# FFN up-projection: transposes of the first gate block's second token tile moved into the first value group's opening products; two layer-1 mod rates raised

A Trainium2 kernel in Tile, reviewed for correctness before it was run.

## The reference

~~~python
import jax, jax.numpy as jnp
from jax import lax
import numpy as np
D_MODEL = 2048
BATCH = 1
SEQ = 256
DEPTH = 2
CHUNK = 64
N_GROUPS = 4
W_G = D_MODEL // N_GROUPS
D_MIX = N_GROUPS * W_G
GMLP_BLOCK = 128
GMLP_HEADS = 4
GMLP_HEAD_DIM = W_G // GMLP_HEADS
MLA_NOPE = 128
MLA_ROPE = 64
MLA_V = 128
MLA_HEADS = W_G // MLA_V
Q_LORA = 3 * D_MODEL // 16
KV_LORA = D_MODEL // 8
ROPE_THETA = 10000.0
Q_BLOCK = 128
SCONV_K = 3
CONF_K = 31
D_FF = 11 * D_MODEL // 4
FFN_K = 3
LN_EPS = 1e-5
RMS_EPS = 1e-6
ALPHA = (2.0 * DEPTH) ** 0.25
BETA = (8.0 * DEPTH) ** -0.25
IN_WIDTHS = (2 * W_G, Q_LORA, KV_LORA, MLA_ROPE, W_G, W_G, W_G, 2 * W_G)
IN_COLS = sum(IN_WIDTHS)
IN_SPLITS = tuple(sum(IN_WIDTHS[:i + 1]) for i in range(len(IN_WIDTHS) - 1))
kernel_name = "hybrid_headgroup_streaming_encoder"
def layer_norm(x, gain=None, bias=None, eps=LN_EPS):
    xf = x.astype(jnp.float32)
    mu = jnp.mean(xf, axis=-1, keepdims=True)
    var = jnp.mean(jnp.square(xf - mu), axis=-1, keepdims=True)
    y = (xf - mu) * lax.rsqrt(var + eps)
    if gain is not None:
        y = y * gain.astype(jnp.float32) + bias.astype(jnp.float32)
    return y.astype(x.dtype)
def rms_norm(x, gain, eps=RMS_EPS):
    xf = x.astype(jnp.float32)
    y = xf * lax.rsqrt(jnp.mean(jnp.square(xf), axis=-1, keepdims=True) + eps)
    return (y * gain.astype(jnp.float32)).astype(x.dtype)
def causal_dwconv(x, w, b=None):
    k = w.shape[0]
    y = lax.conv_general_dilated(
        x, w[:, None, :].astype(x.dtype), window_strides=(1,), padding=[(k - 1, 0)],
        dimension_numbers=("NWC", "WIO", "NWC"), feature_group_count=x.shape[-1])
    if b is not None:
        y = y + b.astype(x.dtype)
    return y
def apply_rope(x, cos, sin):
    x1, x2 = jnp.split(x, 2, axis=-1)
    return jnp.concatenate([x1 * cos - x2 * sin, x2 * cos + x1 * sin], axis=-1)
def gmlp_mixer(uv, ln_g, ln_b, w_s, b_s):
    z = jax.nn.gelu(uv)
    u, v = jnp.split(z, 2, axis=-1)
    v = layer_norm(v, ln_g, ln_b)
    bn, s, _ = v.shape
    vb = v.reshape(bn, s // GMLP_BLOCK, GMLP_BLOCK, GMLP_HEADS, GMLP_HEAD_DIM)
    cpos = jnp.arange(GMLP_BLOCK) // CHUNK
    mask = cpos[None, :] <= cpos[:, None]
    w = jnp.where(mask[None], w_s, 0.0).astype(v.dtype)
    mixed = jnp.einsum("hij,bnjhd->bnihd", w, vb) + b_s.T.astype(v.dtype)[:, :, None]
    return u * mixed.reshape(bn, s, W_G)
def mla_mixer(q_c, kv_c, k_r, q_norm_g, w_uq, kv_norm_g, w_ukv, cos, sin):
    bn, s, _ = q_c.shape
    q = (rms_norm(q_c, q_norm_g) @ w_uq).reshape(bn, s, MLA_HEADS, MLA_NOPE + MLA_ROPE)
    q_nope, q_rope = q[..., :MLA_NOPE], q[..., MLA_NOPE:]
    q_rope = apply_rope(q_rope, cos[:, None, :], sin[:, None, :])
    kv = (rms_norm(kv_c, kv_norm_g) @ w_ukv).reshape(bn, s, MLA_HEADS, MLA_NOPE + MLA_V)
    k_nope, v = kv[..., :MLA_NOPE], kv[..., MLA_NOPE:]
    k_rope = apply_rope(k_r, cos, sin)
    scale = (MLA_NOPE + MLA_ROPE) ** -0.5
    nqb = s // Q_BLOCK
    qn_b = q_nope.reshape(bn, nqb, Q_BLOCK, MLA_HEADS, MLA_NOPE).transpose(1, 0, 2, 3, 4)
    qr_b = q_rope.reshape(bn, nqb, Q_BLOCK, MLA_HEADS, MLA_ROPE).transpose(1, 0, 2, 3, 4)
    k_chunk = jnp.arange(s) // CHUNK
    qc_b = k_chunk.reshape(nqb, Q_BLOCK)
    def block(args):
        qn, qr, qc = args
        sc = (jnp.einsum("bqhd,bkhd->bhqk", qn, k_nope)
              + jnp.einsum("bqhr,bkr->bhqk", qr, k_rope)).astype(jnp.float32) * scale
        mask = k_chunk[None, :] <= qc[:, None]
        sc = jnp.where(mask[None, None], sc, -jnp.inf)
        p = jax.nn.softmax(sc, axis=-1).astype(v.dtype)
        return jnp.einsum("bhqk,bkhd->bqhd", p, v)
    o = lax.map(block, (qn_b, qr_b, qc_b))
    return o.transpose(1, 0, 2, 3, 4).reshape(bn, s, MLA_HEADS * MLA_V)
def short_conv_mixer(b_gate, c_gate, h, w_conv):
    return b_gate * causal_dwconv(c_gate * h, w_conv)
def conformer_conv(ag, w_dw, b_dw, ln_g, ln_b):
    a, g = jnp.split(ag, 2, axis=-1)
    y = a * jax.nn.sigmoid(g)
    y = causal_dwconv(y, w_dw, b_dw)
    return jax.nn.silu(layer_norm(y, ln_g, ln_b))
def conv_ffn(h, w_up, w_conv, b_conv, w_down):
    up = h @ w_up
    gate, val = jnp.split(up, 2, axis=-1)
    gate = causal_dwconv(gate, w_conv, b_conv)
    return (jax.nn.silu(gate) * val) @ w_down
def setup_inputs(seed: int = 0) -> dict:
    key = jax.random.key(seed)
    ks = jax.random.split(key, 32)
    L = DEPTH
    def nrm(k, shape, scale):
        return jax.random.normal(k, shape, jnp.float32) * scale
    return {
        "x": nrm(ks[0], (BATCH, SEQ, D_MODEL), 1.0),
        "c": nrm(ks[1], (BATCH, D_MODEL), 1.0),
        "w_mod": nrm(ks[2], (L, D_MODEL, 6 * D_MODEL), 0.5 * D_MODEL ** -0.5),
        "b_mod": nrm(ks[3], (L, 6 * D_MODEL), 0.01),
        "w_in": nrm(ks[4], (L, D_MODEL, IN_COLS), D_MODEL ** -0.5),
        "gmlp_ln_g": 1.0 + nrm(ks[5], (L, W_G), 0.02),
        "gmlp_ln_b": nrm(ks[6], (L, W_G), 0.02),
        "gmlp_w_s": nrm(ks[7], (L, GMLP_HEADS, GMLP_BLOCK, GMLP_BLOCK), GMLP_BLOCK ** -0.5),
        "gmlp_b_s": nrm(ks[8], (L, GMLP_HEADS, GMLP_BLOCK), 0.02),
        "mla_q_norm": 1.0 + nrm(ks[9], (L, Q_LORA), 0.02),
        "mla_w_uq": nrm(ks[10], (L, Q_LORA, MLA_HEADS * (MLA_NOPE + MLA_ROPE)), Q_LORA ** -0.5),
        "mla_kv_norm": 1.0 + nrm(ks[11], (L, KV_LORA), 0.02),
        "mla_w_ukv": nrm(ks[12], (L, KV_LORA, MLA_HEADS * (MLA_NOPE + MLA_V)), KV_LORA ** -0.5),
        "sconv_w": nrm(ks[13], (L, SCONV_K, W_G), SCONV_K ** -0.5),
        "conf_w_dw": nrm(ks[14], (L, CONF_K, W_G), CONF_K ** -0.5),
        "conf_b_dw": nrm(ks[15], (L, W_G), 0.02),
        "conf_ln_g": 1.0 + nrm(ks[16], (L, W_G), 0.02),
        "conf_ln_b": nrm(ks[17], (L, W_G), 0.02),
        "w_out": nrm(ks[18], (L, D_MIX, D_MODEL), BETA * D_MIX ** -0.5),
        "post_mix_g": 1.0 + nrm(ks[19], (L, D_MODEL), 0.02),
        "post_mix_b": nrm(ks[20], (L, D_MODEL), 0.02),
        "ffn_w_up": nrm(ks[21], (L, D_MODEL, 2 * D_FF), D_MODEL ** -0.5),
        "ffn_w_conv": nrm(ks[22], (L, FFN_K, D_FF), FFN_K ** -0.5),
        "ffn_b_conv": nrm(ks[23], (L, D_FF), 0.02),
        "ffn_w_down": nrm(ks[24], (L, D_FF, D_MODEL), BETA * D_FF ** -0.5),
        "post_ffn_g": 1.0 + nrm(ks[25], (L, D_MODEL), 0.02),
        "post_ffn_b": nrm(ks[26], (L, D_MODEL), 0.02),
    }
def reference(x, c, w_mod, b_mod, w_in, gmlp_ln_g, gmlp_ln_b, gmlp_w_s, gmlp_b_s,
              mla_q_norm, mla_w_uq, mla_kv_norm, mla_w_ukv, sconv_w, conf_w_dw, conf_b_dw,
              conf_ln_g, conf_ln_b, w_out, post_mix_g, post_mix_b, ffn_w_up, ffn_w_conv,
              ffn_b_conv, ffn_w_down, post_ffn_g, post_ffn_b):
    bn, s, d = x.shape
    pos = jnp.arange(s, dtype=jnp.float32)
    inv_freq = ROPE_THETA ** (-jnp.arange(0, MLA_ROPE, 2, dtype=jnp.float32) / MLA_ROPE)
    ang = pos[:, None] * inv_freq[None, :]
    cos = jnp.cos(ang).astype(x.dtype)
    sin = jnp.sin(ang).astype(x.dtype)
    c_act = jax.nn.silu(c)
    for l in range(DEPTH):
        mod = (c_act @ w_mod[l] + b_mod[l]).reshape(bn, 6, d)
        shift_m, scale_m, gate_m = mod[:, 0, None], mod[:, 1, None], mod[:, 2, None]
        shift_f, scale_f, gate_f = mod[:, 3, None], mod[:, 4, None], mod[:, 5, None]
        h = layer_norm(x) * (1.0 + scale_m) + shift_m
        proj = h @ w_in[l]
        uv, q_c, kv_c, k_r, sb, sc, sh, ag = jnp.split(proj, IN_SPLITS, axis=-1)
        y_a = gmlp_mixer(uv, gmlp_ln_g[l], gmlp_ln_b[l], gmlp_w_s[l], gmlp_b_s[l])
        y_b = mla_mixer(q_c, kv_c, k_r, mla_q_norm[l], mla_w_uq[l], mla_kv_norm[l],
                        mla_w_ukv[l], cos, sin)
        y_c = short_conv_mixer(sb, sc, sh, sconv_w[l])
        y_d = conformer_conv(ag, conf_w_dw[l], conf_b_dw[l], conf_ln_g[l], conf_ln_b[l])
        y = jnp.concatenate([y_a, y_b, y_c, y_d], axis=-1) @ w_out[l]
        x = layer_norm(ALPHA * x + (1.0 + gate_m) * y, post_mix_g[l], post_mix_b[l])
        h = layer_norm(x) * (1.0 + scale_f) + shift_f
        y = conv_ffn(h, ffn_w_up[l], ffn_w_conv[l], ffn_b_conv[l], ffn_w_down[l])
        x = layer_norm(ALPHA * x + (1.0 + gate_f) * y, post_ffn_g[l], post_ffn_b[l])
    return x
_drawn_inputs = setup_inputs
def setup_inputs(seed=0):
    import zlib
    import numpy as np
    out = dict(_drawn_inputs(seed))
    spreads = {}
    factors = {'b_mod': 4.303,
     'gmlp_ln_g': 8.0,
     'gmlp_ln_b': 8.0,
     'gmlp_b_s': 8.0,
     'mla_q_norm': 8.0,
     'mla_kv_norm': 8.0,
     'conf_b_dw': 8.0,
     'conf_ln_g': 8.0,
     'conf_ln_b': 8.0,
     'ffn_b_conv': 7.922}
    for name, (base, spread) in spreads.items():
        noise = np.random.default_rng([zlib.crc32(name.encode()), seed]).standard_normal(out[name].shape)
        drawn = base * np.exp(spread * noise) if base else spread * noise
        out[name] = __import__('jax').numpy.asarray(drawn.astype(out[name].dtype))
    for name, factor in factors.items():
        out[name] = (out[name] * factor).astype(out[name].dtype)
    return out
~~~

## The kernel before

This version passed the check below.

Parts that the change does not touch are left out, as marked.

~~~python
from contextlib import ExitStack
import concourse.bass as bass
import concourse.tile as tile
from concourse import mybir
from concourse._compat import with_exitstack
F32 = mybir.dt.float32
F32R = mybir.dt.float32r
AF = mybir.ActivationFunctionType
ALU = mybir.AluOpType
AX = mybir.AxisListType
P = 128
D = 2048
S = 256
DEPTH = 2
W_G = 512
KT = D // P
D_FF = 5632
NF = D_FF // P
Q_LORA = 384
KV_LORA = 256
HEADS = 4
IN_COLS = 4288
C_UV, C_Q, C_SB, C_SC, C_AG = 0, 1024, 1728, 2240, 3264
ALPHA = (2.0 * DEPTH) ** 0.25
LN_EPS = 1e-5
RMS_EPS = 1e-6
ATT_SCALE = 192.0 ** -0.5
NEG = -1e30
SHIFT_M, SCALE_M, GATE_M, SHIFT_F, SCALE_F, GATE_F = range(6)
RATES = [
    dict(B=1.3, attend=1.3, C=1.9, out=1.0, out_next=0.0, out_last=0.0, up_first=0.5, up_late=0.75, up_renewed=0.25, up=0.75, down=0.8, down_next=0.7, down_last=0.0),
    dict(D=1.0, U=0.0, V=0.0, B=0.0, C=0.0, E=1.1, attend=0.0, out=0.85, out_next=0.9, out_last=0.0, up_first=0.3, up_late=0.3, up_renewed=0.3, up=0.3, down=0.7, down_next=0.7, down_last=0.0),
]
STEPS = [
    dict(B=1, C=6, out=2, up=2),
    dict(U=6, B=(1, 4, 5, 5, 5, 5, 5, 5), C=4, E=8, out=0, up=2),
]
PLAIN_UNITS = 2
LATE = 8
MODS_AHEAD = 3
BATCHES = ((0, 4), (4, 4), (8, 4), (12, 4))
FEED_US, BLOCK_US, LEAD_US = 2.7, 0.432, 6.0
UQ_ORDER = [h * 192 + c for h in range(4) for c in range(128)] + [h * 192 + 128 + c for h in range(4) for c in range(64)]
PARAMS = 16 + 2 * (96 + 153 + 176)
class Packed:
    def __init__(self, nc, name, size):
        self.flat = nc.dram_tensor(f"in_{name}_dram", (size,), F32, kind="ExternalInput").ap()
# ... lines 48 to 64 left out
def encoder_kernel(ctx: ExitStack, tc: tile.TileContext, A: dict, consts: bass.AP, out: bass.AP):
    nc = tc.nc
    pe, act, dve, pool = nc.tensor, nc.scalar, nc.vector, nc.gpsimd
    keep = ctx.enter_context(tc.tile_pool(name="keep", bufs=1))
    rawp = ctx.enter_context(tc.tile_pool(name="rawp", bufs=4))
    splitp = ctx.enter_context(tc.tile_pool(name="splitp", bufs=4))
    tmpp = ctx.enter_context(tc.tile_pool(name="tmpp", bufs=4))
    actp = ctx.enter_context(tc.tile_pool(name="actp", bufs=10))
    slotp = ctx.enter_context(tc.tile_pool(name="slotp", bufs=11))
    smallp = ctx.enter_context(tc.tile_pool(name="smallp", bufs=2))
    accp = ctx.enter_context(tc.tile_pool(name="accp", bufs=6, space=bass.MemoryType.PSUM))
    gatep = ctx.enter_context(tc.tile_pool(name="gatep", bufs=2))
    dramp = ctx.enter_context(tc.tile_pool(name="dramp", bufs=4, space=bass.MemoryType.DRAM))
    msp = ctx.enter_context(tc.tile_pool(name="msp", bufs=2, space=bass.MemoryType.PSUM))
    def raw_tile(name):
        return rawp.tile([P, 2048], F32, tag="raw", name=name)
    def tmp_tile(name):
        return tmpp.tile([P, 512], F32, tag="tmp", name=name)
    def ms_tile(name):
        return msp.tile([P, 512], F32, tag="ms", name=name)
    def acc_tile(name):
        return accp.tile([P, 512], F32, tag="acc", name=name)
    def mm(o, lhsT, rhs, start, stop):
        pe.matmul(o, lhsT, rhs, start=start, stop=stop, skip_group_check=True)
    def ident_act(o, i, scale, bias):
        return act.activation(out=o, in_=i, func=AF.Identity, scale=scale, bias=bias)
    def slot(name, dtype=F32):
        return slotp.tile([P, 1024], dtype, tag="slot", name=name)
    cst = keep.tile([P, 1024], F32, name="cst")
    nc.sync.dma_start(out=cst[:, 0:128], in_=consts[:, 0:128])
    ident = cst[:, 0:128]
    rot = cst[:, 128:256]
    idup = cst[0:64, 256:384]
    rotdup = cst[0:64, 384:512]
    cosT = cst[:, 512:768]
    sinT = cst[:, 768:1024]
    ones_r = keep.tile([P, P], F32R, name="ones")
    ones = ones_r.bitcast(F32)
    pool.memset(ones, 1.0)
    mhalf = keep.tile([P, 4], F32, name="mhalf")
    pool.memset(mhalf, -0.5)
    rms_eps = keep.tile([P, 2], F32, name="rms_eps")
# ... lines 107 to 110 left out
    X = []
    for t in range(2):
        x_t = keep.tile([P, D], F32, name=f"x{t}")
        X.append(x_t)
    par = keep.tile([P, -(-PARAMS // 16) * 16], F32, name="par")
# ... lines 116 to 120 left out
    crep = keep.tile([P, D], F32, name="crep")
    for i in range(4):
        ps = acc_tile("ps_c")
        mm(ps, ones[0:1, :], crow[0:1, i * 512 : (i + 1) * 512], True, True)
        act.activation(out=crep[:, i * 512 : (i + 1) * 512], in_=ps, func=AF.Silu)
    at = [16 + l * 425 for l in range(DEPTH)]
    bcol = [par[:, at[l] : at[l] + 96] for l in range(DEPTH)]
    PM = [par[:, at[l] + 96 : at[l] + 249] for l in range(DEPTH)]
    PF = [par[:, at[l] + 249 : at[l] + 425] for l in range(DEPTH)]
# ... lines 130 to 139 left out
    MOD = {}
    last_step = [None]
    data_dep = mybir.DependencyInfo(mybir.DependencyClass.Sync, mybir.DependencyReason.DATA)
    order_dep = mybir.DependencyInfo(mybir.DependencyClass.NoSync, mybir.DependencyReason.DATA)
    def mod_block(l, m, kt, col):
        raw = raw_tile("wmod")
# ... lines 146 to 152 left out
    GATE = {}
    closed = []
    GATES = [(l, m) for l in range(DEPTH) for m in (GATE_M, GATE_F)]
    chores = []
    def chore():
        if chores and chores[0]():
            chores.pop(0)
    def mod_stream(order):
# ... lines 161 to 166 left out
    def column_steps(l, m, k0=0, k1=KT):
        if k0 == 0:
            columns[(l, m)] = [keep.tile([P, KT], F32, name=f"{n}_{l}_{m}") for n in ("sums", "mod")]
        sums, cols = columns[(l, m)]
        for kt in range(k0, k1):
            last_step[0] = mod_block(l, m, kt, sums[:, kt : kt + 1]).ins.name
            if kt == k1 - 1:
                dve.tensor_tensor(
                    out=cols[:, k0:k1], in0=sums[:, k0:k1], in1=bcol[l][:, m * KT + k0 : m * KT + k1], op=ALU.add
                )
                for j in range(k0, k1):
                    MOD[(l, m, j)] = cols[:, j : j + 1]
                if m in (GATE_M, GATE_F) and k1 == KT:
                    chores.extend(gate_rows(l, m, cols))
                if (l, m) == (0, SHIFT_F) and k1 == KT:
                    chores.append(lambda: late_row(cols[:, LATE:KT]))
            yield
            chore()
    late = {"sums": keep.tile([P, 16], F32, name="late"), "then": [], "tasks": []}
    def late_row(cols):
        line = dramp.tile([P, KT - LATE], F32, name="line_late")
        pool.dma_start(out=line, in_=cols)
        late["row"] = gatep.tile([P, D], F32, tag="gate", name="late_row")[:, : (KT - LATE) * P]
# ... lines 190 to 206 left out
    def gate_rows(l, m, cols):
        line = dramp.tile([KT, P], F32, name=f"line_{l}_{m}")
        def turn():
# ... lines 210 to 213 left out
            rows = keep.tile([KT, P], F32, tag="rows", name=f"rows_{l}_{m}")
# ... lines 215 to 217 left out
        def spread():
            if GATES.index((l, m)) > len(closed) + 1:
                return False
            g = gatep.tile([P, D], F32, tag="gate", name=f"gate_{l}_{m}")
# ... lines 222 to 255 left out
    def drain_background():
        while background:
            background.pop(0)()
    def stream(load, products, bg=0):
        item = load()
        flush()
        pending.append(lambda: products(item))
        pump()
        for _ in range(min(bg, len(background))):
            background.pop(0)()
        if late["tasks"]:
            late["tasks"].pop(0)()
    hold = {"cast": [None, 0], "split": [None, 0], "mod": [None, 0]}
    def held(i, kind):
        name, n = hold[kind]
        if n > 0:
            hold[kind][1] = n - 1
            tc.add_manual_dep(i.ins, name, order_dep, reason="the norm is what the next products wait for")
    exact_turn = [0]
    def weights(w, k0, nk, c0, width, exact=False, spare=0):
        w, l = w
        n = nk * width
        if exact:
            parts, per = [], min(nk, max(1, 1024 // width))
            for k in range(0, nk, per):
                if spare:
                    r = slot("wexact")
                else:
                    tag = ("whi", "wlo")[exact_turn[0] % 2]
                    exact_turn[0] += 1
                    r = splitp.tile([P, 1024], F32, tag=tag, name="wexact")
# ... lines 287 to 295 left out
        for k in range(0, nk, per):
            m = per * width
            if k < spare:
                hi, lo = slot("thi", F32R), slot("tlo", F32R)
            else:
                hi = splitp.tile([P, 1024], F32R, tag="whi", name="whi")
                lo = splitp.tile([P, 1024], F32R, tag="wlo", name="wlo")
            r = raw[:, k * width : k * width + m]
            held(act.copy(hi[:, :m], r), "cast")
            i = dve.tensor_tensor(out=lo[:, :m], in0=r, in1=hi[:, :m].bitcast(F32), op=ALU.subtract)
            held(i, "split")
            for j in range(per):
                parts.append((hi[:, j * width : (j + 1) * width], lo[:, j * width : (j + 1) * width]))
        return parts
    def act_pair(name):
        both = actp.tile([P, 4 * S], F32R, tag="act", name=name).rearrange("p (k h t) -> p k h t", k=2, h=2)
        return [both[:, :, 0, :], both[:, :, 1, :], both]
    hT = []
    def new_hT():
        hT[:] = [act_pair("hT") for _ in range(KT // 2)]
    last_cast = [None]
    def split(dst, src):
        hi, lo = dst[:2]
        last_cast[0] = act.copy(hi, src).ins.name
        dve.tensor_tensor(out=lo, in0=src, in1=hi.bitcast(F32), op=ALU.subtract)
    def group(w, c0, width, name, then, ntm=0, nk=2, hF=None, bg=0, spare=0):
        ncm = (width - 512 * ntm) // P
        box = {}
        def products(item, u):
# ... lines 325 to 328 left out
            for part in (range(0, min(4, ncm)), range(4, ncm)):
                for k, (hi, lo) in enumerate(item):
                    kt = u * nk + k
                    st, sp = kt == 0, kt == KT - 1
                    for i in part:
                        o = box["c"][i // 2][:, (i % 2) * S : (i % 2 + 1) * S]
                        off = slice(i * P, (i + 1) * P)
                        first = st and i % 2 == 0
                        if lo is None:
                            mm(o, hi[:, off], hF(kt), first, sp)
                        else:
                            xh, xl = (h[:, kt % 2, :] for h in box["h"][kt // 2][:2])
                            mm(o, hi[:, off], xh, first, False)
                            mm(o, hi[:, off], xl, False, False)
                            mm(o, lo[:, off], xh, False, sp)
            for k, (hi, lo) in enumerate(item):
                kt = u * nk + k
                st, sp = kt == 0, kt == KT - 1
                for i in range(ntm):
                    off = slice(ncm * P + i * 512, ncm * P + (i + 1) * 512)
                    for t in range(2):
                        tok = slice(t * P, (t + 1) * P)
                        o = box["t"][t][i]
                        if lo is None:
                            mm(o, hF(kt)[:, tok], hi[:, off], st, sp)
                        else:
                            xh, xl = (h[:, kt % 2, tok] for h in box["h"][kt // 2][:2])
                            mm(o, xh, hi[:, off], st, False)
                            mm(o, xh, lo[:, off], False, False)
                            mm(o, xl, hi[:, off], False, sp)
        def load(u, spare=spare):
            return weights(w, u * nk, nk, c0, width, hF is not None, spare if u == 0 else 0)
        def end():
            then(box["c"], box["t"])
        return KT // nk, load, products, end, bg
    def group2(w, c0, name, then, bg=0, spare=0, apart=False):
        nk = 4
        box = {}
        def products(item, u):
            if u == 0:
                box["c"] = [acc_tile(f"{name}_c{i}") for i in range(4)]
                box["h"] = list(hT)
            if apart:
                for part in (range(0, 2), range(2, 4)) if u == 0 else (range(0, 4),):
                    for low in (0, 1):
                        for k, w_k in enumerate(item):
                            kt = u * nk + k
                            both = box["h"][kt // 2][2][:, kt % 2, :, :]
                            for i in part:
                                o, a = box["c"][i], w_k[low][:, i * P : (i + 1) * P]
                                if low:
                                    mm(o[:, :S], a, both[:, 0, :], False, kt == KT - 1)
                                else:
                                    mm(o, a, both.rearrange("p h t -> p (h t)"), kt == 0, False)
                return
            for part in (range(0, 2), range(2, 4)):
                for k, (hi, lo) in enumerate(item):
                    kt = u * nk + k
                    both = box["h"][kt // 2][2][:, kt % 2, :, :]
                    for i in part:
                        o = box["c"][i]
                        off = slice(i * P, (i + 1) * P)
                        mm(o, hi[:, off], both.rearrange("p h t -> p (h t)"), kt == 0, False)
                        mm(o[:, :S], lo[:, off], both[:, 0, :], False, kt == KT - 1)
        def load(u):
            return weights(w, u * nk, nk, c0, 512, False, spare if u == 0 else 0)
        return KT // nk, load, products, lambda: then(box["c"]), bg
    def latent_group(w, c0, name, then, hF=None, bg=0):
        nk = 2
        box = {}
        def products(item, u):
            if u == 0:
                box["wide"] = [acc_tile(f"{name}_w{t}")[:, 0:Q_LORA] for t in range(2)]
                box["narrow"] = [acc_tile(f"{name}_n{t}")[:, 0 : 704 - Q_LORA] for t in range(2)]
                box["h"] = list(hT)
            for k, (hi, lo) in enumerate(item):
                kt = u * nk + k
                st, sp = kt == 0, kt == KT - 1
                for t in range(2):
                    tok = slice(t * P, (t + 1) * P)
                    outs = ((box["wide"][t], slice(0, Q_LORA)), (box["narrow"][t], slice(Q_LORA, 704)))
                    if lo is None:
                        for o, c in outs:
                            mm(o, hF(kt)[:, tok], hi[:, c], st, sp)
                        continue
                    xh, xl = (h[:, kt % 2, tok] for h in box["h"][kt // 2][:2])
                    for o, c in outs:
                        mm(o, xh, hi[:, c], st, False)
                    for o, c in outs:
                        mm(o, xh, lo[:, c], False, False)
                    for o, c in outs:
                        mm(o, xl, hi[:, c], False, sp)
        def load(u):
            return weights(w, u * nk, nk, c0, 704, hF is not None)
        return KT // nk, load, products, lambda: then(box["wide"], box["narrow"]), bg
    hN, first = [], []
    def first_group(w, c0, then):
        parts = []
        for u in range(KT // 4):
            parts.extend(p for p, _ in weights(w, 4 * u, 4, c0, 512, True, int(u < 3)))
        def products(t):
            ps = acc_tile(f"first{t}")
            made = []
            for kt in range(KT):
                i = pe.matmul(
                    ps, hN[kt // 4][:, kt % 4, t * P : (t + 1) * P], parts[kt],
                    start=kt == 0, stop=kt == KT - 1, skip_group_check=True,
                )
                made.append(i.ins.name)
            pending.append(lambda: then(t, ps))
            return made
        first.append(products)
        flush()
        for u in range(KT // 4):
            pump()
    def run(g, ahead=0):
        units, load, products, end, bg = g
        loaded = []
        def get(u):
# ... lines 448 to 450 left out
        for u in range(units):
            n = bg[u] if isinstance(bg, tuple) else bg
            stream(lambda: get(u), lambda item, u=u: products(item, u), n)
            pending.extend(postponed)
# ... lines 455 to 457 left out
    def rstd_of(stats, name, want_nmr):
        mv = smallp.tile([P, 2], F32, tag="mv", name=f"mv_{name}", bufs=4)
        dve.bn_aggr(out=mv, in_=stats)
        r = smallp.tile([P, 2], F32, tag="rs", name=f"rs_{name}", bufs=4)
# ... lines 462 to 468 left out
    def new_stats(name):
        return smallp.tile([P, 4, 6], F32, tag="stats", name=f"st_{name}", bufs=4)
    turned = {}
    def to_hN(t, q, r, l, m_shift, m_scale, after=None):
        xn = tmp_tile("xn")
        i = ident_act(xn, X[t][:, q * 512 : (q + 1) * 512], r[:, 0:1], r[:, 1:2])
        if t == 0 and q >= 2:
            tc.add_manual_dep(i.ins, turned[q - 2], order_dep, reason="the first blocks' products come first")
        ps = ms_tile("ps_xT")
        for j in range(4):
            i = pe.transpose(ps[:, j * P : (j + 1) * P], xn[:, j * P : (j + 1) * P], ident)
            if after is not None:
                tc.add_manual_dep(i.ins, after, order_dep, reason="the other tile's products come first")
        for j in range(4):
            src, dst = ps[:, j * P : (j + 1) * P], hN[q][:, j, t * P : (t + 1) * P]
            sc = MOD[(l, m_scale, 4 * q + j)]
            without = (l, m_shift) == (0, SHIFT_F) and 4 * q + j >= LATE
            sh = None if without else MOD[(l, m_shift, 4 * q + j)]
            if t == 0 or j % 2 == 0:
# ... lines 488 to 498 left out
    CHUNKS = ((0, 1024), (1024, 512), (1536, 512))
    def out_proj(l, stage, w, src, order, gate_of, name, post_g, post_b, before, then, plain=0, bg=0):
# ... lines 501 to 531 left out
        def gains():
# ... lines 533 to 538 left out
            if then is not None:
                part = smallp.tile([P, 8], F32, tag="offs", name=f"offs_{name}")
# ... lines 541 to 551 left out
        def norm(t):
            gb = box["gb"]
            mv, r = rstd_of(stats[t], f"{name}p{t}", False)
            if then is not None:
                junk = acc_tile("junk")
                sums = smallp.tile([P, 16], F32, tag="sums", name=f"sums_{name}{t}")
                mean, below, early = sums[:, 10:11], sums[:, 11:12], sums[:, 12:13]
                about = smallp.tile([P, 1], F32, tag="about", name=f"about_{name}{t}")
# ... lines 560 to 588 left out
            if then is not None:
# ... lines 590 to 598 left out
                r2 = smallp.tile([P, 2], F32, tag="rs", name=f"rs_{name}r{t}", bufs=4)
# ... lines 600 to 673 left out
    def mixers(l, w_in, Y, hF=None, first_mod=None, quarter=None):
        pm = PM[l]
        CW = lambda k, j: pm[:, k * 4 + j : k * 4 + j + 1]
        QG = lambda j: pm[:, 124 + j : 125 + j]
        KVG = lambda j: pm[:, 127 + j : 128 + j]
        SW = lambda k, j: pm[:, 129 + k * 4 + j : 130 + k * 4 + j]
        CB = lambda j: pm[:, 141 + j : 142 + j]
        CG = lambda j: pm[:, 145 + j : 146 + j]
        CLB = lambda j: pm[:, 149 + j : 150 + j]
# ... lines 683 to 717 left out
        def conv_d(glu):
            yd = slot("convD").rearrange("p (j s) -> p j s", j=4)
            def tap(j, k):
                if k == 30:
                    ident_act(yd[:, j, :], glu[:, j, :], CW(30, j), CB(j))
                else:
# ... lines 724 to 731 left out
                    if scales:
                        tc.add_manual_dep(i.ins, scales.pop(), data_dep, reason="the power's operands share a port with this")
            scaled = []
            def taps(k):
# ... lines 736 to 739 left out
                if len(scaled) < 4:
                    scaled.append(actp.tile([P, 1024], F32, tag="act", name="scaled").rearrange("p (j s) -> p j s", j=4))
                t, n = scaled[(29 - k) % 4], S - 30 + k
                for j in range(4):
                    i = act.activation(out=t[:, j, :n], in_=glu[:, j, :n], func=AF.Copy, scale=CW(k, j))
                    if attended:
                        tc.add_manual_dep(i.ins, attended[0], order_dep, reason="the latents come first")
# ... lines 747 to 761 left out
        def norm_d(yd):
# ... lines 763 to 785 left out
            def deviation():
                rd = smallp.tile([P, 4], F32, tag="rd", name="rd")
# ... lines 788 to 818 left out
        def gelu_v(t, ps):
# ... lines 820 to 822 left out
            if hF is None:
                tc.add_manual_dep(i.ins, last_cast[0], order_dep, reason="the norm is what the next products wait for")
        def mix_v():
# ... lines 826 to 830 left out
            for t in range(2):
                st = smallp.tile([P, 1, 6], F32, tag="stA", name="stA")
# ... lines 833 to 862 left out
        def mix_b(wide, narrow):
            if hF is None:
                wq0, wq1, wkv = raw_tile("wq0"), raw_tile("wq1"), raw_tile("wkv")
                WQ = [wq0[:, 0:768], wq0[:, 768:1536], wq1[:, 0:768]]
                WKV = [wkv[:, 0:1024], wkv[:, 1024:2048]]
            else:
                WQ = [actp.tile([P, 1024], F32, tag="act", name=f"wq{j}")[:, 0:768] for j in range(3)]
                WKV = [actp.tile([P, 1024], F32, tag="act", name=f"wkv{j}") for j in range(2)]
# ... lines 871 to 884 left out
            ss = smallp.tile([P, 8], F32, tag="rr", name="ss")
            rr = smallp.tile([P, 8], F32, tag="rr", name="rr")
# ... lines 887 to 907 left out
        def attend(WQ, WKV, lat, q01, rr):
            qg = slot("qg")[:, :768].rearrange("p (j s) -> p j s", j=3)
            kvr = slot("kvr")[:, :768].rearrange("p (j s) -> p j s", j=3)
            def behind(i):
                if stepped:
                    tc.add_manual_dep(i.ins, stepped[0], order_dep, reason="these steps' weights land before the latents turn")
            def turn(ps, o, parts):
                for t in range(2):
                    n = parts[t].shape[1]
# ... lines 917 to 986 left out
            def softmax(blk, g):
# ... lines 988 to 996 left out
                sm = smallp.tile([P, 16], F32, tag="sm", name="sm", bufs=3)
# ... lines 998 to 1027 left out
                return pt
            def turned(pt, blk, g):
                ps = ms_tile("ps_pT")
                for i in range(4):
# ... lines 1032 to 1119 left out
        phase(l, "U")
        run(group2(w_in, C_UV, f"U{l}", mix_uv, bg=STEPS[l]["U"], apart=True))
        phase(l, "B")
        run(latent_group(w_in, C_Q, f"B{l}", mix_b, bg=STEPS[l]["B"]))
        phase(l, "C")
        run(group2(w_in, C_SC, f"Cc{l}", first_c, bg=STEPS[l]["C"], apart=True))
        run(group2(w_in, C_SC + 512, f"Ch{l}", second_c, bg=STEPS[l]["C"], apart=True))
        phase(l, "E")
        run(group2(w_in, C_SB, f"E{l}", joined_e, bg=STEPS[l]["E"], apart=True))
        drain_background()
    def by_blocks(l, w_in, hF, first_mod, quarter, mix_d, mix_u, gelu_v, mix_v, mix_b, mix_c, mix_e):
# ... lines 1131 to 1134 left out
        blocks = [lambda kt=kt, m=m: first_mod(kt, m) for kt in range(KT) for m in (SHIFT_M, SCALE_M)]
        at = {"mods": 0, "dma": 10.0, "dve": 15.0, "pe": 0.0}
        ready = {}
        def mods_for(kt):
            while at["mods"] < len(blocks) and (
                at["mods"] < 2 * (kt + 1) or at["pe"] - at["dma"] > LEAD_US
            ):
                modulated = blocks[at["mods"]]()
# ... lines 1143 to 1150 left out
        def load(kt, nk, c0, width):
            mods_for(kt + nk - 1)
            got = weights(w_in, kt, nk, c0, width, True)
            at["dma"] += FEED_US * nk * width / 2048
            at["pe"] = max(at["pe"], at["dma"] + 1.6, ready[kt + nk - 1]) + nk * width / P * BLOCK_US
            return [w for w, _ in got]
        def channels(ps, kt, w, start, stop):
            for i in range(w.shape[1] // P):
                o = ps[i // 2][:, (i % 2) * S : (i % 2 + 1) * S]
                mm(o, w[:, i * P : (i + 1) * P], hf(kt), start and i % 2 == 0, stop)
        def keep_part(g, ps):
            if len(parts[g]) < len(BATCHES) - 1:
                both = actp.tile([P, 1024], F32, tag="act", name=f"part{g}")
                for i in range(2):
                    act.copy(both[:, i * 512 : (i + 1) * 512], ps[i])
                parts[g].append(both)
            else:
                parts[g].append(ps)
        def total(g):
            *sums, ps = parts[g]
            for other in sums[1:]:
                dve.tensor_tensor(out=sums[0], in0=sums[0], in1=other, op=ALU.add)
            halves = [sums[0][:, i * 512 : (i + 1) * 512] for i in range(2)]
            for i in range(2):
                dve.tensor_tensor(out=halves[i], in0=ps[i], in1=halves[i], op=ALU.add)
# ... lines 1176 to 1178 left out
        for k0, nkt in BATCHES:
            accV = [ms_tile(f"V{l}_{t}") for t in range(2)]
            for kt in range(k0, k0 + nkt):
                d, uv = load(kt, 1, C_AG, 1024)[0], load(kt, 1, C_UV, 1024)[0]
# ... lines 1183 to 1185 left out
                def product_du(kt=kt, d=d, uv=uv):
                    channels(accD, kt, d, kt == 0, kt == KT - 1)
                    channels(accU, kt, uv[:, :512], kt == 0, kt == KT - 1)
                for product in (product_v, product_du) if kt == k0 + nkt - 1 else (product_du, product_v):
                    product()
            keep_part("V", accV)
            if k0 + nkt == KT:
# ... lines 1193 to 1197 left out
            for kt in range(k0, k0 + nkt, 2):
                es.extend(load(kt, 2, C_SB, 512))
            accE = [ms_tile(f"E{l}_{i}") for i in range(2)]
            for kt, w in enumerate(es, k0):
                channels(accE, kt, w, kt == k0, kt == k0 + nkt - 1)
            keep_part("E", accE)
        sumE = total("E")
        postponed.append(mix_v)
        phase(l, "B")
        run(latent_group(w_in, C_Q, f"B{l}", mix_b, hF=hf, bg=STEPS[l]["B"]))
        phase(l, "C")
        def mix_ce(cps, tps):
            mix_c(cps, tps)
            mix_e(sumE, None)
        run(group(w_in, C_SC, 1024, f"C{l}", mix_ce, hF=hf, bg=STEPS[l]["C"]), 2)
    def ffn_up(l, G):
        pf = PF[l]
        w = (A["ffn_w_up"], l)
        col = lambda k, j: pf[:, k * NF + j : k * NF + j + 1]
        for c0 in range(0, D_FF, 512):
            gi, j0 = c0 // 512, c0 // P
            phase(l, "up_first" if gi == 0 else "up_late" if gi == 1 else "up")
            def second(cps):
                out = []
                for b in range(2):
                    t = tmp_tile("second").rearrange("p (j s) -> p j s", j=2)
                    for i in range(2):
                        act.copy(t[:, i, :], cps[2 * b + i][:, S:])
                        out.append(t[:, i, :])
                return out
            def gated(cps, j0=j0):
                G.append(slot("g").rearrange("p (j s) -> p j s", j=4))
# ... lines 1230 to 1232 left out
            def conv(j0):
                if l == 0 and j0 < 8:
                    late["then"].append([lambda j=j0 + i: gate_late(j) for i in range(4)])
                else:
                    background.extend([lambda j=j0 + i: gate_conv(j) for i in range(4)])
            def gate_late(j):
                x = G[j // 4][:, j % 4, :]
                at = j + j // 4 * 4
                ident_act(x, x, 1.0, late["sums"][:, at : at + 1])
                gate_conv(j)
            def gated_first(t, ps):
                if t == 0:
                    G.append(slot("g").rearrange("p (j s) -> p j s", j=4))
                rows = tmp_tile("gt")
                act.copy(rows, ps)
                pt = ms_tile("ps_gT")
                for j in range(4):
                    pe.transpose(pt[:, j * P : (j + 1) * P], rows[:, j * P : (j + 1) * P], ident)
                dve.tensor_copy(G[0][:, :, t * P : (t + 1) * P], pt.rearrange("p (j s) -> p j s", j=4))
                if t == 1:
                    conv(0)
            def gate_conv(j):
                x = G[j // 4][:, j % 4, :]
                u = tmp_tile("u")[:, :S]
                ident_act(u, x, col(2, j), col(3, j))
                for k, sh in ((1, 1), (0, 2)):
                    dve.scalar_tensor_tensor(
                        out=u[:, sh:], in0=x[:, : S - sh], scalar=col(k, j), in1=u[:, sh:], op0=ALU.mult, op1=ALU.add
                    )
                act.activation(out=x, in_=u, func=AF.Silu)
            def valued_late(cps, gi=gi):
                v = slot("value").rearrange("p (j s) -> p j s", j=4)
                for i, t in enumerate(second(cps)):
                    dve.tensor_tensor(out=v[:, i, :], in0=cps[i][:, :S], in1=t, op=ALU.add)
                def value(j):
                    g = G[gi][:, j, :]
                    dve.scalar_tensor_tensor(
                        out=g, in0=v[:, j, :], scalar=late["sums"][:, 8 * gi + 4 + j : 8 * gi + 5 + j], in1=g,
                        op0=ALU.add, op1=ALU.mult,
                    )
                late["then"].append([lambda j=j: (value(j), value(j + 1)) for j in (0, 2)])
            def valued(cps, j0=j0):
                drain_background()
                for i, t in enumerate(second(cps)):
                    dve.tensor_tensor(out=t, in0=cps[i][:, :S], in1=t, op=ALU.add)
                    g = G[j0 // 4][:, i, :]
                    dve.tensor_tensor(out=g, in0=g, in1=t, op=ALU.mult)
            if gi == 0:
                first_group(w, c0, gated_first)
            else:
                run(group2(w, c0, f"g{l}{gi}", gated))
            if gi < 2:
                phase(l, "up_renewed" if gi == 1 else "up_late")
            v = group2(w, D_FF + c0, f"v{l}{gi}", valued_late if l == 0 and gi < 2 else valued, bg=STEPS[l]["up"])
            run(renewing(v) if l == 0 and gi == 1 else v)
        assert not late["tasks"] and not late["then"]
    def renewing(g):
        units, load, products, end, bg = g
        def then(item, u):
            products(item, u)
            for kt in range(max(LATE, 4 * u), 4 * u + 4):
                h, col = hN[kt // 4][:, kt % 4, :], MOD[(0, SHIFT_F, kt)]
                hi, lo = (x[:, kt % 2, :] for x in hT[kt // 2][:2])
                ident_act(hi, h, 1.0, col)
                dve.scalar_tensor_tensor(
                    out=lo, in0=h, scalar=col, in1=hi.bitcast(F32), op0=ALU.add, op1=ALU.subtract
                )
        return units, load, then, end, bg
    def normed_T(hF):
        mvs, rs = [], []
        for t in range(2):
# ... lines 1304 to 1308 left out
            rs.append(r)
        powers = last_power[0].ins.name
        spare = acc_tile("spare")
        def warm(i, n):
            for _ in range(n):
                j = pe.matmul(spare[:, :P], ident, ident, start=True, stop=True, skip_group_check=True)
                tc.add_manual_dep(j.ins, i.ins.name, order_dep, reason="the transposes come first")
        def quarter(q, after):
            for t, (mv, r) in enumerate(zip(mvs, rs)):
# ... lines 1318 to 1322 left out
                if after is not None:
                    tc.add_manual_dep(i.ins, after, order_dep, reason="the first block's products come first")
                ps = ms_tile("ps_xT")
                for j in range(4):
                    i = pe.transpose(ps[:, j * P : (j + 1) * P], xn[:, j * P : (j + 1) * P], ident)
                if q == 0:
                    warm(i, (8, 14)[t])
# ... lines 1330 to 1332 left out
    def first_mod_of(hF, powers):
        sums = {}
        def block(kt, m):
            if m == SHIFT_M:
                sums[kt] = keep.tile([P, 2], F32, name=f"sums_0_{kt}")
            i = mod_block(0, m, kt, sums[kt][:, m : m + 1])
            if m == SHIFT_M:
                if kt == 0:
                    tc.add_manual_dep(i.ins, powers, data_dep, reason="the power's operands share a port with this")
                return
            both = keep.tile([P, 2], F32, name=f"mod_0_{kt}")
            bias = bcol[0].rearrange("p (m k) -> p m k", m=6)[:, 0:2, kt]
            dve.tensor_tensor(out=both, in0=sums[kt], in1=bias, op=ALU.add)
            sh, sc = both[:, 0:1], both[:, 1:2]
            h = hF[kt // 4][:, kt % 4, :]
            return ident_act(h, h, sc, sh).ins.name
        return block
    def needs(l, *ms):
# ... lines 1351 to 1354 left out
    def modulated(l, m_shift, m_scale):
        made = []
        def then(t, r):
            if t == 0:
                hN[:] = [slot(f"hN{q}").rearrange("p (j s) -> p j s", j=4) for q in range(4)]
            for q in range(4):
                to_hN(t, q, r, l, m_shift, m_scale, made[11 + q] if t == 1 else None)
            made[:] = first[0](t)
            if t == 1:
                for kind, n in (("cast", 4), ("split", 4), ("mod", 6)):
                    hold[kind] = [last_norm[kind == "cast"].ins.name, n]
                first.clear()
                new_hT()
                for kt in range(0, KT, 2):
                    split(hT[kt // 2], hN[kt // 4][:, kt % 4 : kt % 4 + 2, :])
        return then
    def gate(l, m):
        def make():
# ... lines 1373 to 1375 left out
    for l in range(DEPTH):
        Y = {}
# ... lines 1378 to 1399 left out
        G = []
# ... lines 1401 to 1416 left out
_PLAIN = ["x", "c", "post_mix_g", "post_mix_b", "post_ffn_g", "post_ffn_b"]
_PACKED = ["w_mod", "w_in", "w_out", "ffn_w_up", "ffn_w_down", "mla_w_uq", "mla_w_ukv"]
# ... lines 1419 to 1441 left out
def _constants():
# ... lines 1443 to 1460 left out
    c[:, 512:768] = np.tile(np.cos(ang.astype(np.float64)), (4, 1)).astype(np.float32)
    c[:, 768:1024] = np.tile(np.sin(ang.astype(np.float64)), (4, 1)).astype(np.float32)
    return c
def build(inputs):
# ... lines 1465 to 1471 left out
    for name, a in direct.items():
        a = np.ascontiguousarray(a)
        arrays[f"in_{name}_dram"] = a
        A[name] = nc.dram_tensor(f"in_{name}_dram", a.shape, F32, kind="ExternalInput").ap()
# ... lines 1476 to 1478 left out
    out = nc.dram_tensor("out_0_dram", (1, S, D), F32, kind="ExternalOutput").ap()
# ... lines 1480 to 1490 left out
~~~

## The change

The first gate block is computed token-major, so its sums must be transposed on TensorE before they enter `G[0]`. The second tile's transposes wait for a ScalarE copy, and they used to stand ahead of the value group's products. The change issues the value group's first high product before those transposes and its low product after them, so TensorE has work while the copy finishes. Manual order edges fix that sequence, and two layer-1 entries of `RATES` rise slightly.

~~~diff
--- before.py
+++ after.py
@@ -28,9 +28,9 @@
 NEG = -1e30
 SHIFT_M, SCALE_M, GATE_M, SHIFT_F, SCALE_F, GATE_F = range(6)
 RATES = [
     dict(B=1.3, attend=1.3, C=1.9, out=1.0, out_next=0.0, out_last=0.0, up_first=0.5, up_late=0.75, up_renewed=0.25, up=0.75, down=0.8, down_next=0.7, down_last=0.0),
-    dict(D=1.0, U=0.0, V=0.0, B=0.0, C=0.0, E=1.1, attend=0.0, out=0.85, out_next=0.9, out_last=0.0, up_first=0.3, up_late=0.3, up_renewed=0.3, up=0.3, down=0.7, down_next=0.7, down_last=0.0),
+    dict(D=1.0, U=0.0, V=0.0, B=0.0, C=0.0, E=1.3, attend=0.0, out=0.95, out_next=0.9, out_last=0.0, up_first=0.3, up_late=0.3, up_renewed=0.3, up=0.3, down=0.7, down_next=0.7, down_last=0.0),
 ]
 STEPS = [
     dict(B=1, C=6, out=2, up=2),
     dict(U=6, B=(1, 4, 5, 5, 5, 5, 5, 5), C=4, E=8, out=0, up=2),
@@ -84,9 +84,9 @@
         return msp.tile([P, 512], F32, tag="ms", name=name)
     def acc_tile(name):
         return accp.tile([P, 512], F32, tag="acc", name=name)
     def mm(o, lhsT, rhs, start, stop):
-        pe.matmul(o, lhsT, rhs, start=start, stop=stop, skip_group_check=True)
+        return pe.matmul(o, lhsT, rhs, start=start, stop=stop, skip_group_check=True)
     def ident_act(o, i, scale, bias):
         return act.activation(out=o, in_=i, func=AF.Identity, scale=scale, bias=bias)
     def slot(name, dtype=F32):
         return slotp.tile([P, 1024], dtype, tag="slot", name=name)
@@ -360,9 +360,9 @@
             return weights(w, u * nk, nk, c0, width, hF is not None, spare if u == 0 else 0)
         def end():
             then(box["c"], box["t"])
         return KT // nk, load, products, end, bg
-    def group2(w, c0, name, then, bg=0, spare=0, apart=False):
+    def group2(w, c0, name, then, bg=0, spare=0, apart=False, inner=None):
         nk = 4
         box = {}
         def products(item, u):
             if u == 0:
@@ -387,10 +387,13 @@
                     both = box["h"][kt // 2][2][:, kt % 2, :, :]
                     for i in part:
                         o = box["c"][i]
                         off = slice(i * P, (i + 1) * P)
-                        mm(o, hi[:, off], both.rearrange("p h t -> p (h t)"), kt == 0, False)
-                        mm(o[:, :S], lo[:, off], both[:, 0, :], False, kt == KT - 1)
+                        high = mm(o, hi[:, off], both.rearrange("p h t -> p (h t)"), kt == 0, False)
+                        turned = inner(high) if inner is not None and kt == 0 and i == 0 else None
+                        low = mm(o[:, :S], lo[:, off], both[:, 0, :], False, kt == KT - 1)
+                        if turned is not None:
+                            tc.add_manual_dep(low.ins, turned, order_dep, reason="the turned sums come between the two")
         def load(u):
             return weights(w, u * nk, nk, c0, 512, False, spare if u == 0 else 0)
         return KT // nk, load, products, lambda: then(box["c"]), bg
     def latent_group(w, c0, name, then, hF=None, bg=0):
@@ -1213,8 +1216,9 @@
     def ffn_up(l, G):
         pf = PF[l]
         w = (A["ffn_w_up"], l)
         col = lambda k, j: pf[:, k * NF + j : k * NF + j + 1]
+        turns = []
         for c0 in range(0, D_FF, 512):
             gi, j0 = c0 // 512, c0 // P
             phase(l, "up_first" if gi == 0 else "up_late" if gi == 1 else "up")
             def second(cps):
@@ -1244,14 +1248,23 @@
                 if t == 0:
                     G.append(slot("g").rearrange("p (j s) -> p j s", j=4))
                 rows = tmp_tile("gt")
                 act.copy(rows, ps)
-                pt = ms_tile("ps_gT")
-                for j in range(4):
-                    pe.transpose(pt[:, j * P : (j + 1) * P], rows[:, j * P : (j + 1) * P], ident)
-                dve.tensor_copy(G[0][:, :, t * P : (t + 1) * P], pt.rearrange("p (j s) -> p j s", j=4))
+                def turn(behind=None):
+                    pt = ms_tile("ps_gT")
+                    for j in range(4):
+                        i = pe.transpose(pt[:, j * P : (j + 1) * P], rows[:, j * P : (j + 1) * P], ident)
+                        if behind is not None:
+                            tc.add_manual_dep(i.ins, behind, order_dep, reason="the first high product comes first")
+                    dve.tensor_copy(G[0][:, :, t * P : (t + 1) * P], pt.rearrange("p (j s) -> p j s", j=4))
+                    return i.ins.name
+                turns.append(turn if t == 1 else turn())
                 if t == 1:
                     conv(0)
+            def between(high):
+                first_turned, turn = turns
+                tc.add_manual_dep(high.ins, first_turned, order_dep, reason="the first tile's turned sums come first")
+                return turn(high.ins.name)
             def gate_conv(j):
                 x = G[j // 4][:, j % 4, :]
                 u = tmp_tile("u")[:, :S]
                 ident_act(u, x, col(2, j), col(3, j))
@@ -1282,9 +1295,9 @@
             else:
                 run(group2(w, c0, f"g{l}{gi}", gated))
             if gi < 2:
                 phase(l, "up_renewed" if gi == 1 else "up_late")
-            v = group2(w, D_FF + c0, f"v{l}{gi}", valued_late if l == 0 and gi < 2 else valued, bg=STEPS[l]["up"])
+            v = group2(w, D_FF + c0, f"v{l}{gi}", valued_late if l == 0 and gi < 2 else valued, bg=STEPS[l]["up"], inner=between if gi == 0 else None)
             run(renewing(v) if l == 0 and gi == 1 else v)
         assert not late["tasks"] and not late["then"]
     def renewing(g):
         units, load, products, end, bg = g
~~~

## The check

The check is the build for the chip, then a run in the instruction-level simulator with its race detector on. The run must end, and the outputs must be finite and agree with the reference within bounds. The ways it can end:

A. it passes
B. a data race: two accesses to the same memory (SBUF, PSUM or DRAM) that nothing orders, a PSUM bank conflict among them
C. a semaphore race: a wait that different increments can meet, or an increment or clear that is not ordered with a wait and can change what the wait sees
D. deadlock or hang: instructions wait on each other for ever, whether the build finds the cycle, the simulator stops, or the run times out
E. NaN or inf turns up in an output or on the way
F. wrong values: finite, but they differ from the reference by more than the check allows
G. a read of memory that was never written or still holds another tile's data, or an access out of bounds
H. the build refuses the kernel: no space, an operand or instruction that the hardware rules do not allow, or a check of the builder such as low-precision accumulation
I. the chip stops the program with an error

## The review, before the run

**PE order edges: safe.** `between` makes the first high product follow tile 0's last transpose. Tile 1's transposes follow `high`, and `low` follows the last of them. All are TensorE instructions traced in that same order with `order_dep`, so no cycle forms.

**How often `inner` fires: safe.** The condition `kt == 0 and i == 0` holds once, for `u == 0` in the first part. Only the `gi == 0` value group passes `inner`, and it does not take the `apart` path. `turns` is fresh per `ffn_up` call and holds a name and a function by then. The new local `turned` in `products` does not touch the outer dictionary.

**PSUM: safe.** The transposes write an `ms` bank while the open group sits in an `acc` bank, so no start flag clears the group's written-bits. Two `first` tiles plus four value tiles fit the six `acc` buffers. `first1` is evacuated by `act.copy(rows, ps)`, which has not moved.

**`tmp` slots: safe.** `rows` of tile 1 now lives longer. With two `u` tiles beside it, that is three of four buffers.

**`RATES`.** The new values shift when modulation steps are emitted. Nothing visible depends on the exact rate.

**`G[0]`: who writes, who reads, in what traced order.** This is the place to distrust. Tile 0 writes columns 0–127 of each channel block and tile 1 writes columns 128–255. Tile 1's `dve.tensor_copy` now sits inside `turn`, which runs only from `products(item, 0)` of the value group. `gated_first` still ends with `if t == 1: conv(0)`, outside `turn`.

In layer 0, `conv(0)` appends to `late["then"]`, which runs later. In layer 1 it executes `background.extend(...)` with four `gate_conv` calls at once.

`stream` for the layer-1 value group at `u = 0` goes as follows:
- `item = load()`, then `flush()`. By the end of this flush both `gated_first` calls should have run, here or in the flush in `first_group`.
- `pending.append(lambda: products(item))` only queues the products.
- `for _ in range(min(bg, len(background))): background.pop(0)()` follows, with `bg = STEPS[1]["up"] = 2`.

So `gate_conv(0)` and `gate_conv(1)` are traced before `products(item, 0)`, which waits for the flush of `u = 1`. Likely nothing older is queued ahead of them: layer 1's mixers end in `drain_background()`.

`gate_conv(0)` executes `ident_act(u, x, col(2, j), col(3, j))` with `x = G[0][:, 0, :]`, all 256 columns. Columns 128–255 have no earlier writer in this tile, so dependency tracking has no read-after-write edge to add. The later `tensor_copy` is instead ordered behind these reads as write-after-read. That means no race and no deadlock, only the wrong order.

`G[0]` takes one of eleven `slot` buffers, all long since used by layer 0 and the mixers. The unwritten half therefore still holds an earlier tile's bytes, which the simulator refuses to hand out.

If the read were allowed, the values would be wrong anyway. The late copy would overwrite tokens 128–255 of 256 channels with raw sums that miss the convolution and SiLU.

Before the change the copy was traced inside `gated_first`, ahead of `conv(0)`. Moving `conv(0)` into `between`, after `turn`, would restore that order.

**What could rescue it.** `flush` and the end of `out_proj` are not shown. If both `gated_first` calls were only flushed at `u = 1`, just before `products(item, 0)`, the pops would come after the turn. The explicit `flush()` in `first_group`, and the `hold` counts meant for the following loads, argue against that.

Chances: A 13%, B 2%, C 1%, D 3%, E 3%, F 5%, G 70%, H 2%, I 1%.

Forecast: G

## The result

The version read memory that it had not written, or went out of bounds.

~~~text
RuntimeError: Attempt to read data for sbuf tensor g_11673 (id: 1771) accessed memory that's potentially conflicting with
  - thi_11295 (line 92, id: 1710)
~~~

## The repair

A later version passed the same check. Against the failing version:

~~~diff
--- before.py
+++ after.py
@@ -1250,22 +1250,22 @@
                 rows = tmp_tile("gt")
                 act.copy(rows, ps)
                 def turn(behind=None):
                     pt = ms_tile("ps_gT")
                     for j in range(4):
                         i = pe.transpose(pt[:, j * P : (j + 1) * P], rows[:, j * P : (j + 1) * P], ident)
                         if behind is not None:
                             tc.add_manual_dep(i.ins, behind, order_dep, reason="the first high product comes first")
                     dve.tensor_copy(G[0][:, :, t * P : (t + 1) * P], pt.rearrange("p (j s) -> p j s", j=4))
+                    if t == 1:
+                        conv(0)
                     return i.ins.name
                 turns.append(turn if t == 1 else turn())
-                if t == 1:
-                    conv(0)
             def between(high):
                 first_turned, turn = turns
                 tc.add_manual_dep(high.ins, first_turned, order_dep, reason="the first tile's turned sums come first")
                 return turn(high.ins.name)
             def gate_conv(j):
                 x = G[j // 4][:, j % 4, :]
                 u = tmp_tile("u")[:, :S]
                 ident_act(u, x, col(2, j), col(3, j))
                 for k, sh in ((1, 1), (0, 2)):
@@ -1290,19 +1290,21 @@
                     dve.tensor_tensor(out=t, in0=cps[i][:, :S], in1=t, op=ALU.add)
                     g = G[j0 // 4][:, i, :]
                     dve.tensor_tensor(out=g, in0=g, in1=t, op=ALU.mult)
             if gi == 0:
                 first_group(w, c0, gated_first)
             else:
                 run(group2(w, c0, f"g{l}{gi}", gated))
             if gi < 2:
                 phase(l, "up_renewed" if gi == 1 else "up_late")
-            v = group2(w, D_FF + c0, f"v{l}{gi}", valued_late if l == 0 and gi < 2 else valued, bg=STEPS[l]["up"], inner=between if gi == 0 else None)
+            then = valued_late if l == 0 and gi < 2 else valued
+            inner = between if gi == 0 else None
+            v = group2(w, D_FF + c0, f"v{l}{gi}", then, bg=STEPS[l]["up"], inner=inner)
             run(renewing(v) if l == 0 and gi == 1 else v)
         assert not late["tasks"] and not late["then"]
     def renewing(g):
         units, load, products, end, bg = g
         def then(item, u):
             products(item, u)
             for kt in range(max(LATE, 4 * u), 4 * u + 4):
                 h, col = hN[kt // 4][:, kt % 4, :], MOD[(0, SHIFT_F, kt)]
                 hi, lo = (x[:, kt % 2, :] for x in hT[kt // 2][:2])
~~~

## Which parts matter

Each of these was run through the same check:

- only the part of the repair at lines 1259 to 1262 (from `return i.ins.name`) of the failing version: passed the check
- only the part of the repair at lines 1299 to 1299 (from `v = group2(w, D_FF + c0, f"v{l}{gi}", valued_late if l == 0 and gi < 2`) of the failing version: read memory that it had not written, or went out of bounds, as before

## Why

**The fault.** The change moved one of the two copies that fill `G[0]` to a later point in the trace. The code that queues the readers stayed where it was.

`turn` holds `dve.tensor_copy(G[0][:, :, t * P : (t + 1) * P], ...)`. For tile 0 it still runs inside `gated_first`. For tile 1 it is only stored by `turns.append(turn if t == 1 else turn())`, and `between` calls it from the value group's products at `kt == 0 and i == 0`. Directly after the append, `gated_first` still executes `if t == 1: conv(0)`.

In layer 1, `conv(0)` takes the branch `background.extend([lambda j=j0 + i: gate_conv(j) for i in range(4)])`. `STEPS[1]["up"]` is 2, so the value group's `stream` for unit 0 does the following:
1. It loads, then flushes.
2. It queues `products(item)` with `pending.append(...)` and calls `pump()`.
3. It pops two background entries, `gate_conv(0)` and `gate_conv(1)`.

The products of unit 0, and the tile-1 copy with them, are traced at a later flush. The bodies of `flush` and `pump` are left out, but the outcome fits this order.

**How the message arises.** `ident_act(u, x, col(2, j), col(3, j))` reads `x = G[j // 4][:, j % 4, :]`, all 256 tokens. Only tokens 0–127 have a writer earlier in the trace. For tokens 128–255 Tile has no read-after-write edge to add. The later copy is ordered after the read instead.

`G[0]` comes from `slot("g")`, a buffer of the 11-deep tag `slot`. The message names that tile as `g_11673` and the earlier owner as `thi_11295`. The latter comes from `slot("thi", F32R)` in `weights`. "line 92" is the `return slotp.tile(...)` line, counted from the second diff hunk. The unwritten half still belonged to the old weight tile, and the simulator refused the read.

**The repair.** The part at lines 1259 to 1262 moves `if t == 1: conv(0)` into `turn`, after the `tensor_copy`. The convolutions are now queued only once both halves of `G[0]` have been written in the trace. Tile then has a real writer for every column that `gate_conv` reads. That part alone passed, so it is a cure and not a silenced check: the order of data changes, not the checking.

The other part names `then` and `inner` before the `group2` call. It leaves the arguments the same, and alone it failed as before.

The raised `RATES`, the order edges and the split of high and low products all stay in the passing version. None of them is the fault.

**What stays open.** The message names neither the layer nor the instruction. Layer 0 sends `conv(0)` through `late["then"]`, whose consumer is left out. That layer 1's first `gate_conv` did the read is drawn from the code. The repair moves `conv(0)` in both layers, so the runs do not separate them.

## On a chip

Yes, by the code, though no chip run is shown: nothing in the instruction order would stop the read, so `gate_conv(0)` and `gate_conv(1)` would work on stale bytes for tokens 128–255. The late copy would then overwrite that half of those 256 channels with raw sums lacking the convolution and SiLU, giving wrong values with no error.

## The review in hindsight

The review was right. The deciding step was to ask when each writer of `G[0]` is traced rather than when it would execute. It set `conv(0)`, still "outside `turn`", against a copy that now runs only from `products(item, 0)`. It then walked `stream` with `bg = STEPS[1]["up"] = 2` and saw two `gate_conv` calls traced first.

It also chose the right letter among the consequences. A late writer becomes a write-after-read, so there is neither race nor cycle, and the unwritten half of a reused slot is what the simulator objects to. The fix it proposed, queuing `conv(0)` after the turn, gives by the code the same order as the repair, though that form was not run.

One small gap: its list of the steps in `stream` goes from `pending.append` straight to the background pops and leaves out the visible call `pump()` between them. Had `pump` run the queued products, the order would have been safe. The review should have named that among the things that could rescue the version.

## What to carry to other kernels

When a write is moved into a callback that runs later, find every reader that was queued beside the old write and check that it is now traced after the new one. Tile orders accesses by the sequence in which the code issues them, so a reader traced first gets no edge from its intended writer, and the write is merely placed behind it. Check partial writes separately: a tile half filled before the read can still expose the previous owner's bytes in the other half. Manual order edges among the moved TensorE instructions do not protect readers on other engines.
